# A change to a kernel

A Trainium2 kernel in Tile. Each change is traced through the code before it is run; then its result is given, and at the end why.

## The inputs

From the reference program:

~~~python
D_MODEL = 2048
BATCH = 1
SEQ = 256
DEPTH = 2
N_MIXERS = 2
N_LAYERS_A = (DEPTH + N_MIXERS - 1) // N_MIXERS
N_LAYERS_B = DEPTH // N_MIXERS
CHUNK = 64
EPS = 1e-6
A_HEADS = 8
A_DV = D_MODEL // A_HEADS
A_DK = A_DV // 2
A_QK = A_HEADS * A_DK
A_V = A_HEADS * A_DV
A_IN = 2 * A_QK + 2 * A_V + 4 * A_HEADS
B_EXPAND = 128
B_HEADS = D_MODEL // B_EXPAND
B_DK = B_EXPAND
B_DV = D_MODEL // B_HEADS
B_F = B_HEADS * B_DK
B_V = B_HEADS * B_DV
B_IN = 3 * B_F + 2 * B_V
D_FF = 5504
CONV_W = 3
kernel_name = "hybrid_mlstm_hgrn2_convglu_encoder"
_drawn_inputs = setup_inputs
def setup_inputs(seed: int = 0) -> dict:
    key = jax.random.key(seed)
    ks = jax.random.split(key, 20)
    f32 = jnp.float32
    nrm = lambda k, shape, scale: jax.random.normal(k, shape, f32) * scale
    i_bias = -3.0 + 0.1 * jax.random.normal(ks[0], (N_LAYERS_A, 2, A_HEADS), f32)
    f_bias = jnp.linspace(3.0, 6.0, A_HEADS, dtype=f32) + 0.1 * jax.random.normal(ks[1], (N_LAYERS_A, 2, A_HEADS), f32)
    b_gate = jnp.stack([i_bias[:, 0], f_bias[:, 0], i_bias[:, 1], f_bias[:, 1]], axis=1).reshape(N_LAYERS_A, 4 * A_HEADS)
    return {
        "x": jax.random.normal(ks[2], (BATCH, SEQ, D_MODEL), f32),
        "norm_mix_g": 1.0 + nrm(ks[3], (DEPTH, D_MODEL), 0.02),
        "norm_ffn_g": 1.0 + nrm(ks[4], (DEPTH, D_MODEL), 0.02),
        "mlstm_w_in": nrm(ks[5], (N_LAYERS_A, D_MODEL, A_IN), D_MODEL ** -0.5),
        "mlstm_b_gate": b_gate,
        "mlstm_head_g": 1.0 + nrm(ks[6], (N_LAYERS_A, A_V), 0.02),
        "mlstm_w_out": nrm(ks[7], (N_LAYERS_A, A_V, D_MODEL), A_V ** -0.5),
        "hgrn_w_in": nrm(ks[8], (N_LAYERS_B, D_MODEL, B_IN), D_MODEL ** -0.5),
        "hgrn_lb": nrm(ks[9], (DEPTH, B_F), 0.5),
        "hgrn_head_g": 1.0 + nrm(ks[10], (N_LAYERS_B, B_V), 0.02),
        "hgrn_w_out": nrm(ks[11], (N_LAYERS_B, B_V, D_MODEL), B_V ** -0.5),
        "ffn_w_up": nrm(ks[12], (DEPTH, D_MODEL, 2 * D_FF), D_MODEL ** -0.5),
        "ffn_conv_w": nrm(ks[13], (DEPTH, CONV_W, D_FF), CONV_W ** -0.5),
        "ffn_conv_b": nrm(ks[14], (DEPTH, D_FF), 0.02),
        "ffn_w_down": nrm(ks[15], (DEPTH, D_FF, D_MODEL), D_FF ** -0.5),
        "final_g": 1.0 + nrm(ks[16], (D_MODEL,), 0.02),
    }
def setup_inputs(seed=0):
    import zlib
    import numpy as np
    out = dict(_drawn_inputs(seed))
    spreads = {}
    factors = {'mlstm_head_g': 3.77,
     'hgrn_head_g': 21.318,
     'ffn_conv_b': 3.556,
     'final_g': 8.444,
     'norm_ffn_g': 3.522}
    for name, (base, spread) in spreads.items():
        noise = np.random.default_rng([zlib.crc32(name.encode()), seed]).standard_normal(out[name].shape)
        drawn = base * np.exp(spread * noise) if base else spread * noise
        out[name] = __import__('jax').numpy.asarray(drawn.astype(out[name].dtype))
    for name, factor in factors.items():
        out[name] = (out[name] * factor).astype(out[name].dtype)
    return out
~~~

## The kernel

This version passes the check below.

~~~python
from contextlib import ExitStack
import numpy as np
import concourse.bass as bass
import concourse.tile as tile
from concourse import mybir
F32 = mybir.dt.float32
F32R = mybir.dt.float32r
I32 = mybir.dt.int32
AF = mybir.ActivationFunctionType
ALU = mybir.AluOpType
PSUM = bass.MemoryType.PSUM
P = 128
T = 256
D = 2048
KT = D // P
FT = 5504 // P
FA = 22
FB = FT - FA
AH = 8
BH = 16
EPS = 1e-6
QSCALE = 128 ** -0.5
BIG = 1.0e4
NEG = -3.0e38
_COLS = [
    ("mix_g", 2 * KT), ("ffn_g", 2 * KT), ("a_head_g", KT), ("b_head_g", KT), ("final_g", KT),
    ("lb", 2 * KT), ("b_gate", 1), ("conv_b", 2 * FT), ("conv_w", 2 * 3 * FT),
]
OFF, _n = {}, 0
for _name, _w in _COLS:
    OFF[_name] = _n
    _n += _w
NPP = _n
STEP = 1.9
SPREAD = 2.4
LOOK = 3
RAW = 3
WB = 4
MIX = 4
FIRST = (0, 1, 2, 4, 7, 10, 13, 16)
LEVELS = (1, 2, 4, 8, 16, 32, 64)
C_ID, C_MF, C_MB, C_LV = 0, 128, 384, 640
NCST = C_LV + len(LEVELS) * P
def trunk_kernel(ctx, tc, xT, pp_d, cst_d, w_first, w_aq, w_ak, w_av, w_ao, w_aout,
                 w_bq, w_bv, w_bg, w_bout, w_up, w_down, out, mscr, stop=9):
    nc = tc.nc
    act, dve, pool, pe = nc.scalar, nc.vector, nc.gpsimd, nc.tensor
    keep = ctx.enter_context(tc.tile_pool(name="keep", bufs=1))
    wpool = ctx.enter_context(tc.tile_pool(name="wpool", bufs=1))
    ev = ctx.enter_context(tc.tile_pool(name="ev", bufs=1))
    psm = ctx.enter_context(tc.tile_pool(name="psm", bufs=4, space=PSUM))
    psa = ctx.enter_context(tc.tile_pool(name="psa", bufs=4, space=PSUM))
    pp = keep.tile([P, NPP], F32, name="pp")
    cst = keep.tile([P, NCST], F32, name="cst")
    ones = keep.tile([P, T], F32, name="ones")
    pad = keep.tile([P, 8], F32, name="pad")
    hmx = keep.tile([P, 2], F32, name="mhalf")
    hx = keep.tile([P, KT, T], F32, name="hx")
    hT = [hx[:, k] for k in range(KT)]
    ident = cst[:, C_ID:C_ID + P]
    def col(name, i):
        o = OFF[name] + i
        return pp[:, o:o + 1]
    def aux(name):
        return psa.tile([P, 512], F32, tag="aux", name=name)
    class Side:
        def __init__(self):
            self.now, self.jobs = 0.0, []
        def push(self, gen):
            self.jobs.append([gen, self.now])
        def step(self, job):
            try:
                job[1] = self.now + (next(job[0]) or STEP)
            except StopIteration:
                self.jobs.remove(job)
        def tick(self, dt):
            self.now += dt
            for job in list(self.jobs):
                if job[1] <= self.now:
                    self.step(job)
        def until(self, ready):
            while not ready():
                assert self.jobs
                for job in list(self.jobs):
                    self.step(job)
        def drain(self):
            self.until(lambda: not self.jobs)
    side = Side()
    class Chunk:
        def __init__(self, kind, src, nk, x, done, before=None, last=False):
            self.last = last
            self.kind, self.src, self.nk, self.x, self.done, self.before = kind, src, nk, x, done, before
            self.width = {"fm": 256, "tm": 512, "first": 512 + P}[kind]
    def split_weights(chunks):
        first = True
        for ch in chunks:
            total = ch.nk * ch.width
            cuts = [0]
            if ch.last and total % 1024:
                cuts.append(total % 1024)
            if first:
                cuts = [k * ch.width for k in FIRST]
            while cuts[-1] < total:
                cuts.append(min(total, cuts[-1] + 2048))
            step = ch.width if first else 1024
            for b0, b1 in zip(cuts, cuts[1:]):
                n = b1 - b0
                raw = wpool.tile([P, 2048], F32, tag="raw", bufs=RAW, name="raw")
                nc.sync.dma_start(raw[:, :n], ch.src[:, b0:b0 + n])
                if first:
                    k0, k1 = b0 // ch.width, b1 // ch.width
                    (nc.scalar if k0 < 2 else nc.sync).dma_start(hx[:, k0:k1], xT[:, k0:k1])
                    if k0 == 0:
                        nc.scalar.dma_start(pp[:, 0:KT], pp_d[:, 0:KT])
                for c0 in range(0, n, step):
                    m = min(step, n - c0)
                    wh = wpool.tile([P, 1024], F32R, tag="wh", bufs=WB, name="wh")
                    wl = wpool.tile([P, 1024], F32R, tag="wl", bufs=WB, name="wl")
                    r = raw[:, c0:c0 + m]
                    act.copy(wh[:, :m], r)
                    dve.tensor_tensor(wl[:, :m], r, wh[:, :m].bitcast(F32), ALU.subtract)
                    yield wh, wl, m // ch.width
            first = False
    def stream(chunks):
        pieces = split_weights(chunks)
        ready = []
        def fetch():
            p = next(pieces, None)
            if p is not None:
                ready.append(p)
        for _ in range(LOOK):
            fetch()
        for ch in chunks:
            if ch.before:
                ch.before()
            ps = [psm.tile([P, 512], F32, tag="mm", name="mm") for _ in range(3 if ch.kind == "first" else 2)]
            k = 0
            while k < ch.nk:
                fetch()
                wh, wl, n = ready.pop(0)
                if ch.last:
                    for f in range(2):
                        for kk in range(n):
                            x, c = ch.x(k + kk), kk * 256 + f * P
                            terms = ((wh, 0), (wl, 0), (wh, T))
                            for i, (w, o) in enumerate(terms):
                                pe.matmul(ps[f][:, 0:T], w[:, c:c + P], x[:, o:o + T], start=(k + kk == 0 and i == 0),
                                          stop=(k + kk == ch.nk - 1 and i == 2))
                    k += n
                    continue
                for kk in range(n):
                    x = ch.x(k)
                    st, sp = k == 0, k == ch.nk - 1
                    if ch.kind != "fm":
                        c = slice(kk * 512, (kk + 1) * 512)
                        for t in range(2):
                            xh, xl = x[:, t * P:(t + 1) * P], x[:, T + t * P:T + (t + 1) * P]
                            pe.matmul(ps[t], xh, wh[:, c], start=st, stop=False)
                            pe.matmul(ps[t], xh, wl[:, c], start=False, stop=False)
                            pe.matmul(ps[t], xl, wh[:, c], start=False, stop=sp)
                        if ch.kind == "first":
                            pe.matmul(ps[2], wh[:, 512:512 + P], x, start=st, stop=False)
                            pe.matmul(ps[2][:, 0:T], wl[:, 512:512 + P], x[:, 0:T], start=False, stop=sp)
                        side.tick(1.3)
                    else:
                        for f in range(len(ps)):
                            c = kk * ch.width + f * P
                            pe.matmul(ps[f], wh[:, c:c + P], x, start=st, stop=False)
                            pe.matmul(ps[f][:, 0:T], wl[:, c:c + P], x[:, 0:T], start=False, stop=sp)
                        side.tick(0.325 * len(ps))
                    k += 1
            ch.done(ps)
    def split(dst, src, gcol):
        act.activation(dst[:, 0:T], src, AF.Copy, scale=gcol)
        dve.scalar_tensor_tensor(dst[:, T:2 * T], src, gcol, dst[:, 0:T].bitcast(F32), ALU.mult, ALU.subtract)
    def fm_sum(ps, dst):
        b = ev.tile([P, T], F32, tag="b", bufs=3, name="b")
        act.copy(b, ps[:, T:2 * T])
        dve.tensor_tensor(dst, ps[:, 0:T], b, ALU.add)
    def fm_scaled(ps, R, dst, scale=None):
        fm_sum(ps, dst)
        if scale is None:
            dve.tensor_tensor(dst, dst, R, ALU.mult)
        else:
            dve.scalar_tensor_tensor(dst, dst, scale, R, ALU.mult, ALU.mult)
    def late(dst, src):
        tc.keep_in_program_order(nc.sync.dma_start(dst, src))
    class Norm:
        def __init__(self, gname, goff, final=False, first=False):
            self.first = first
            self.g, self.o, self.final = gname, goff, final
            self.xs, self.pc = [], None
        def add(self, k):
            if self.final:
                if k % 2 == 0:
                    self.xs.append(keep.tile([P, 2, T], F32, tag=f"xt{k}", name=f"hg{k}"))
                act.activation(self.xs[k // 2][:, k % 2], hT[k], AF.Copy, scale=col(self.g, self.o + k))
            else:
                t = keep.tile([P, 2 * T], F32R, tag=f"xt{k}", name=f"xt{k}")
                split(t, hT[k], col(self.g, self.o + k))
                self.xs.append(t)
            if self.first:
                return
            eng = dve if k >= KT - 2 else pool
            if k == 0:
                self.acc = ev.tile([P, T], F32, tag="acc", bufs=2, name="acc")
                eng.tensor_tensor(self.acc, hT[k], hT[k], ALU.mult)
                return
            s = ev.tile([P, T], F32, tag="sq", bufs=2, name="sq")
            eng.tensor_tensor(s, hT[k], hT[k], ALU.mult)
            if k < KT - 2 or not self.final:
                eng.tensor_tensor(self.acc, self.acc, s, ALU.add)
                s = self.acc
            if k >= (KT - 3 if self.final else KT - 1):
                if self.pc is None:
                    self.pc = [aux("pc") for _ in range(2)]
                for t in range(2):
                    pe.matmul(self.pc[t][:, 0:1], s[:, t * P:(t + 1) * P], ones[:, 0:1],
                              start=(k == KT - 3 or not self.final), stop=(k == KT - 1))
            if k == KT - 1:
                self.finish()
        def squares(self, i, mp):
            s = mp.tile([P, 4 * T], F32, tag="sq4", bufs=2, name="sq4")
            act.activation(s, hx[:, 4 * i:4 * i + 4].rearrange("p a b -> p (a b)"), AF.Square)
            if i == 0:
                self.acc4 = s
                return
            dve.tensor_tensor(self.acc4, self.acc4, s, ALU.add)
            if i == 3:
                a = self.acc4
                dve.tensor_tensor(a[:, 0:2 * T], a[:, 0:2 * T], a[:, 2 * T:4 * T], ALU.add)
                dve.tensor_tensor(a[:, 0:T], a[:, 0:T], a[:, T:2 * T], ALU.add)
                self.pc = [aux("pc") for _ in range(2)]
                for t in range(2):
                    pe.matmul(self.pc[t][:, 0:1], a[:, t * P:(t + 1) * P], ones[:, 0:1], start=True, stop=True)
                self.finish()
        def finish(self):
            self.rc = ev.tile([P, 2], F32, tag="rc", bufs=2, name="rc")
            for t in range(2):
                dve.tensor_scalar(self.rc[:, t:t + 1], self.pc[t][:, 0:1], 1.0 / D, EPS, ALU.mult, ALU.add)
            pool.tensor_tensor(self.rc, self.rc, hmx, ALU.pow)
            dg = ev.tile([P, T], F32, tag="sq", bufs=2, name="dg")
            for t in range(2):
                dve.tensor_scalar(dg[:, t * P:(t + 1) * P], ident, self.rc[:, t:t + 1], None, ALU.mult)
            self.pr = aux("pr")
            for t in range(2):
                pe.matmul(self.pr[:, t * P:(t + 1) * P], ones[:, 0:P], dg[:, t * P:(t + 1) * P], start=True, stop=True)
            self.R = ev.tile([P, T], F32, tag="R", bufs=2, name="R")
            act.copy(self.R, self.pr[:, 0:T])
        def x(self, k):
            return self.xs[k]
    def head_scale(ss, width):
        rs = ev.tile([P, 2], F32, tag="rs", bufs=6, name="rs")
        dve.tensor_scalar(rs, ss, 1.0 / width, EPS, ALU.mult, ALU.add)
        pool.tensor_tensor(rs, rs, hmx, ALU.pow)
        return rs
    def project(wsrc, nk, x, norm):
        def done(c):
            def f_(ps):
                for f in range(2):
                    k = 2 * c + f
                    if norm is not None and norm.final and c == 7:
                        dve.tensor_tensor(hT[k], hT[k], ps[f][:, 0:T], ALU.add)
                        norm.add(k)
                        continue
                    b = ev.tile([P, T], F32, tag="b", bufs=3, name="b")
                    act.copy(b, ps[f][:, T:2 * T])
                    dve.tensor_tensor(hT[k], hT[k], ps[f][:, 0:T], ALU.add)
                    dve.tensor_tensor(hT[k], hT[k], b, ALU.add)
                    if norm is not None:
                        norm.add(k)
            return f_
        return [Chunk("fm", wsrc(c), nk, x, done(c), last=(norm is not None and norm.final and c == 7))
                for c in range(8)]
    def slot(j, name, more=None):
        where = keep if j < KT else more
        return where.tile([P, 2 * T], F32R, tag=f"yt{j}", name=f"{name}{j}")
    def mlstm(norm, nxt):
        YT = [None] * KT
        H = 64
        stack, startup = ExitStack(), ExitStack()
        cp = tc.tile_pool(name="cols", bufs=1)
        box = {}
        def first_x(k):
            if k == len(norm.xs):
                norm.add(k)
            if k in (5, 9, 12, 15):
                if k == 5:
                    box["sp"] = startup.enter_context(tc.tile_pool(name="sp", bufs=1))
                norm.squares((5, 9, 12, 15).index(k), box["sp"])
                if k == 15:
                    startup.close()
            if k == 10:
                late(cst[:, 0:C_LV], cst_d[:, 0:C_LV])
                late(pp[:, KT:], pp_d[:, KT:])
            return norm.xs[k]
        def begin():
            c = stack.enter_context(cp)
            box["cc"] = c.tile([P, 2, H], F32, name="cc")
            box["emn"] = c.tile([P, 2, H], F32, name="emn")
            box["mp"] = stack.enter_context(tc.tile_pool(name="ml", bufs=1))
        def gates(ps):
            with tc.tile_pool(name="gt", bufs=1) as gp:
                R = norm.R
                gz = gp.tile([P, T], F32, name="gz")
                fm_scaled(ps, R, gz)
                dve.tensor_scalar(gz, gz, col("b_gate", 0), None, ALU.add)
                xf = gp.tile([H, T], F32, tag="xf", name="xf")
                e = gp.tile([H, T], F32, name="e")
                u = gp.tile([H, T], F32, tag="u", name="u")
                l = gp.tile([H, T], F32, tag="l", name="l")
                lf = gp.tile([H, T], F32, name="lf")
                dve.tensor_scalar(xf, gz[H:P], 0.0, None, ALU.min)
                act.activation(e, gz[H:P], AF.Abs)
                act.activation(e, e, AF.Exp, scale=-1.0)
                dve.tensor_scalar(u, e, 1.0, None, ALU.add)
                act.activation(l, u, AF.Ln)
                dve.scalar_tensor_tensor(e, u, 1.0, e, ALU.subtract, ALU.subtract)
                dve.reciprocal(u, u)
                dve.tensor_tensor(e, e, u, ALU.mult)
                dve.tensor_tensor(lf, xf, l, ALU.subtract)
                dve.tensor_tensor(lf, lf, e, ALU.add)
                B = gp.tile([H, T], F32, tag="l", name="B")
                pool.memset(B, 0.0)
                f_, b_ = slice(0, 32), slice(32, 64)
                scan = dve.tensor_tensor_scan
                scan(B[f_, 128:256], ones[f_, 128:256], lf[f_, 128:256], 0.0, ALU.mult, ALU.add)
                scan(B[f_, 126::-1], ones[f_, 0:127], lf[f_, 127:0:-1], 0.0, ALU.mult, ALU.subtract)
                scan(B[b_, 127::-1], ones[b_, 0:128], lf[b_, 127::-1], 0.0, ALU.mult, ALU.add)
                scan(B[b_, 129:256], ones[b_, 0:127], lf[b_, 128:255], 0.0, ALU.mult, ALU.subtract)
                C = gp.tile([H, T + 2], F32, name="C")
                M = gp.tile([H, T + 2], F32, tag="u", name="M")
                m = gp.tile([H, T], F32, tag="xf", name="m")
                dve.tensor_tensor(C[:, 1:T + 1], gz[0:H], B, ALU.subtract)
                dve.tensor_tensor(C[f_, 0:1], lf[f_, 0:1], B[f_, 0:1], ALU.subtract)
                dve.tensor_tensor(C[b_, T + 1:T + 2], lf[b_, T - 1:T], B[b_, T - 1:T], ALU.subtract)
                scan(M[f_, 0:T + 1], C[f_, 0:T + 1], C[f_, 0:T + 1], NEG, ALU.max, ALU.max)
                scan(M[b_, T + 1:0:-1], C[b_, T + 1:0:-1], C[b_, T + 1:0:-1], NEG, ALU.max, ALU.max)
                dve.tensor_tensor(m, B, M[:, 1:T + 1], ALU.add)
                pool.dma_start(mscr, M[:, 1:T + 1])
                def turn():
                    pt = aux("pt")
                    for t in range(2):
                        pe.transpose(pt[:, t * H:(t + 1) * H], C[:, 1 + t * P:1 + (t + 1) * P], ident[0:H, 0:H])
                        pe.transpose(pt[:, P + t * H:P + (t + 1) * H], m[:, t * P:(t + 1) * P], ident[0:H, 0:H])
                    act.copy(box["cc"], pt[:, 0:P].rearrange("p (a b) -> p a b", a=2))
                    act.activation(box["emn"], pt[:, P:2 * P].rearrange("p (a b) -> p a b", a=2), AF.Exp, scale=-1.0)
                turn()
        segs = [
            (0, 256, 0, 0, 0, cst[:, C_MF:C_MF + 256]),
            (256, 384, 1, 0, 128, cst[:, C_MF:C_MF + 128]),
            (384, 512, 0, 1, 0, cst[:, C_MB + 128:C_MB + 256]),
            (512, 768, 1, 1, 0, cst[:, C_MB:C_MB + 256]),
        ]
        def weights(hd):
            mp, cc = box["mp"], box["cc"]
            Mb = mp.tile([P, 2, T], F32, tag="Mb", bufs=2, name="Mb")
            for dr in range(2):
                r = dr * 32 + hd
                pool.dma_start(Mb[:, dr], mscr[r:r + 1].broadcast_to([P, T]))
            W = mp.tile([P, 768], F32, tag="W", bufs=2, name="W")
            for lo, hi, s, dr, t0, mk in segs:
                cs = cc[:, s, dr * 32 + hd:dr * 32 + hd + 1]
                dve.scalar_tensor_tensor(W[:, lo:hi], Mb[:, dr, t0:t0 + hi - lo], cs, mk, ALU.subtract, ALU.max)
            act.activation(W, W, AF.Exp, scale=-1.0)
            return W
        def head(st, j):
            mp, emn = box["mp"], box["emn"]
            hd = 2 * st["pr"] + j
            q, k, V, W = st["q"][j], st["k"][j], st["V"], st["W"][j]
            S = aux("S")
            for s in range(2):
                pe.matmul(S[:, s * T:(s + 1) * T], k[:, s * P:(s + 1) * P], q, start=True, stop=True)
            for lo, hi, s, dr, t0, mk in segs:
                dve.tensor_tensor(W[:, lo:hi], W[:, lo:hi], S[:, s * T + t0:s * T + t0 + hi - lo], ALU.mult)
            Wh = mp.tile([P, 768], F32R, tag="Wh", bufs=2, name="Wh")
            Wl = mp.tile([P, 768], F32R, tag="Wl", bufs=2, name="Wl")
            act.copy(Wh, W)
            dve.tensor_tensor(Wl, W, Wh.bitcast(F32), ALU.subtract)
            yield 3.9
            y = mp.tile([P, 2, T], F32, tag="y", bufs=2, name="y")
            for t, dr, terms in ((0, 0, ((0, 0),)), (0, 1, ((384, 0), (512, 1))),
                                 (1, 0, ((128, 0), (256, 1))), (1, 1, ((640, 1),))):
                pn = aux("pn")
                parts = [(w[:, o:o + P], v[:, s, j, :]) for o, s in terms for w, v in ((Wh, V[0]), (Wh, V[1]), (Wl, V[0]))]
                for i, (w, v) in enumerate(parts):
                    pe.matmul(pn[:, 0:258], w, v, start=(i == 0), stop=(i == len(parts) - 1))
                rd = mp.tile([P, 1], F32, tag="rd", bufs=4, name="rd")
                act.activation(rd, pn[:, 256:257], AF.Abs)
                dve.tensor_tensor(rd, rd, emn[:, t, dr * 32 + hd:dr * 32 + hd + 1], ALU.max)
                dve.reciprocal(rd, rd)
                if dr == 0:
                    act.activation(y[:, t], pn[:, 0:256], AF.Copy, scale=rd)
                else:
                    dve.scalar_tensor_tensor(y[:, t], pn[:, 0:256], rd, y[:, t], ALU.mult, ALU.add)
                yield 1.3
            ss = mp.tile([P, 2], F32, tag="ss", bufs=2, name="ss")
            for t in range(2):
                jk = ev.tile([P, T], F32, tag="jk", bufs=1, name="jk")
                act.activation(jk, y[:, t], AF.Square, accum_out=ss[:, t:t + 1])
            st["y"][j] = (y, head_scale(ss, 256))
        def finish(st):
            for j in range(2):
                while st["y"][j] is None:
                    yield
                y, rs = st["y"][j]
                pz = aux("pz")
                for t in range(2):
                    dve.scalar_tensor_tensor(y[:, t], y[:, t], rs[:, t:t + 1], st["sg"][:, t, j * T:(j + 1) * T],
                                             ALU.mult, ALU.mult)
                yield
                for t in range(2):
                    for v in range(2):
                        pe.transpose(pz[:, v * T + t * P:v * T + (t + 1) * P], y[:, t, v * P:(v + 1) * P], ident)
                for v in range(2):
                    i = 2 * (2 * st["pr"] + j) + v
                    YT[i] = slot(i, "ya")
                    split(YT[i], pz[:, v * T:(v + 1) * T], col("a_head_g", i))
                yield
        chunks = []
        for pr in range(AH // 2):
            st = dict(pr=pr, y=[None, None], W=[None, None])
            def done_v(ps, st=st):
                Vh = box["mp"].tile([P, 2, 2, 258], F32R, tag="Vh", bufs=1, name="Vh")
                Vl = box["mp"].tile([P, 2, 2, 258], F32R, tag="Vl", bufs=1, name="Vl")
                for t in range(2):
                    act.copy(Vh[:, t, :, 256:258], pad[:, 0:4].rearrange("p (a b) -> p a b", a=2))
                    act.copy(Vl[:, t, :, 256:258], pad[:, 4:8].rearrange("p (a b) -> p a b", a=2))
                    v, sc = ps[t].rearrange("p (a b) -> p a b", a=2), norm.rc[:, t:t + 1]
                    act.activation(Vh[:, t, :, 0:256], v, AF.Copy, scale=sc)
                    dve.scalar_tensor_tensor(Vl[:, t, :, 0:256], v, sc, Vh[:, t, :, 0:256].bitcast(F32),
                                             ALU.mult, ALU.subtract)
                st["V"] = (Vh, Vl)
            def done_q(ps, st=st):
                st["q"] = [box["mp"].tile([P, T], F32, tag="q", bufs=2, name="q") for _ in range(2)]
                for j in range(2):
                    fm_scaled(ps[j], norm.R, st["q"][j], QSCALE)
                for j in range(2):
                    st["W"][j] = weights(2 * st["pr"] + j)
            def done_k(ps, st=st):
                st["k"] = [box["mp"].tile([P, T], F32, tag="k", bufs=2, name="k") for _ in range(2)]
                for j in range(2):
                    fm_scaled(ps[j], norm.R, st["k"][j])
                    side.push(head(st, j))
            def done_o(ps, st=st):
                sg = box["mp"].tile([P, 2, 512], F32, tag="sg", bufs=1, name="sg")
                for t in range(2):
                    act.activation(sg[:, t], ps[t], AF.Sigmoid, scale=norm.rc[:, t:t + 1])
                st["sg"] = sg
                side.push(finish(st))
            def done_first(ps, done_v=done_v):
                done_v(ps[0:2])
                gates(ps[2])
            if pr == 0:
                chunks.append(Chunk("first", w_first, KT, first_x, done_first, begin))
            else:
                chunks.append(Chunk("tm", w_av[pr - 1], KT, norm.x, done_v))
            chunks.append(Chunk("fm", w_aq[pr], KT, norm.x, done_q))
            chunks.append(Chunk("fm", w_ak[pr], KT, norm.x, done_k))
            chunks.append(Chunk("tm", w_ao[pr], KT, norm.x, done_o))
        def yx(k):
            side.until(lambda: YT[k] is not None)
            return YT[k]
        def end():
            side.drain()
            stack.close()
        tail = project(lambda c: w_aout[c], KT, yx, nxt)
        tail[1].before = end
        return chunks + tail
    def hgrn(norm, nxt):
        YT = [None] * KT
        stack = ExitStack()
        box = {}
        def begin():
            mp = box["mp"] = stack.enter_context(tc.tile_pool(name="hg", bufs=1))
            late(cst[:, C_LV:], cst_d[:, C_LV:])
            lb = box["lb"] = mp.tile([P, KT], F32, name="lb")
            oml = box["oml"] = mp.tile([P, KT], F32, name="oml")
            t0 = mp.tile([P, 2, KT], F32, name="t0")
            t1 = mp.tile([P, KT], F32, name="t1")
            raw = pp[:, OFF["lb"]:OFF["lb"] + 2 * KT].rearrange("p (a b) -> p a b", a=2)
            dve.tensor_tensor(t1, raw[:, 0], raw[:, 1], ALU.max)
            for i in range(2):
                dve.tensor_tensor(t0[:, i], raw[:, i], t1, ALU.subtract)
            act.activation(t0, t0, AF.Exp)
            dve.tensor_tensor(t1, t0[:, 0], t0[:, 1], ALU.add)
            dve.reciprocal(t1, t1)
            for i in range(2):
                dve.tensor_tensor(t0[:, i], t0[:, i], t1, ALU.mult)
            dve.tensor_tensor(lb, t0[:, 0], t0[:, 1], ALU.add)
            dve.tensor_tensor(lb, lb, t0[:, 0], ALU.subtract)
            dve.tensor_scalar(oml, lb, -1.0, 1.0, ALU.mult, ALU.add)
        def blocks(z, h, a, b):
            v = z[:, 0:2 * (T + h)].rearrange("k (p x) -> k p x", p=2)[:, :, a:b]
            return v.rearrange("k p (m j) -> k m p j", j=2 * h)[:, :, :, 0:h]
        def gview(g, n, start, h):
            v = g[:, start:start + 2 * (n - 1)].rearrange("k (p x) -> k p x", p=2)[:, :, 0::2]
            return v.rearrange("k p m -> k m p").unsqueeze(3).broadcast_to([P, n // 2, 2, h])
        def take(hd, what, ps):
            mp = box["mp"]
            st = heads[hd]
            if what == 0:
                st["q"] = mp.tile([P, T], F32, tag="q", bufs=2, name="q")
                fm_scaled(ps, norm.R, st["q"], box["oml"][:, hd:hd + 1])
                st["QK"] = mp.tile([P, 1152], F32, tag="QK", bufs=2, name="QK")
                st["G"] = mp.tile([P, 768], F32, tag="G0", bufs=2, name="G")
                return
            dr = what - 1
            lb, oml = box["lb"], box["oml"]
            QZ, KZ, G = st["QK"][:, 0:512], st["QK"][:, 512:1024], st["G"]
            z = mp.tile([P, T], F32, tag="z", bufs=2, name="z")
            fm_scaled(ps, norm.R, z)
            g = G[:, dr * T:(dr + 1) * T]
            kz = KZ[:, dr * T:(dr + 1) * T]
            act.activation(g, z, AF.Sigmoid)
            act.activation(kz, z, AF.Sigmoid, scale=-1.0)
            dve.tensor_scalar(g, g, oml[:, hd:hd + 1], lb[:, hd:hd + 1], ALU.mult, ALU.add)
            pool.tensor_tensor(QZ[:, (1 - dr) * T:(2 - dr) * T], st["q"], g, ALU.mult)
            if dr == 0:
                pool.tensor_copy(G[:, 512:768], g)
            else:
                st["ks"] = mp.tile([P, T], F32, tag="ks", bufs=2, name="ks")
                pool.tensor_tensor(st["ks"], KZ[:, 0:T], KZ[:, T:2 * T], ALU.add)
                side.push(head(hd))
        def head(hd):
            mp = box["mp"]
            st = heads[hd]
            QZ, KZ = st["QK"][:, 0:640], st["QK"][:, 512:1152]
            q, ks, G = st["q"], st["ks"], st["G"]
            AT = mp.tile([P, 4, P], F32, tag="AT", bufs=2, name="AT")
            pool.memset(AT[:, 0::3], 0.0)
            def put(ps, mask):
                dve.copy_predicated(AT[:, 0::3], mask.bitcast(I32).unsqueeze(1).broadcast_to([P, 2, P]),
                                    ps[:, 0:T].rearrange("p (a b) -> p a b", a=2))
            def gather(z, h, tag):
                m = mp.tile([P, T], F32, tag=tag, bufs=MIX, name=tag)
                dve.tensor_copy(m.rearrange("k (m p j) -> k m p j", p=2, j=h), blocks(z, h, 0, T))
                return m
            km, qm = gather(KZ, 1, "km"), gather(QZ, 1, "qm")
            pd = aux("pd")
            for t in range(2):
                c = slice(t * P, (t + 1) * P)
                pe.matmul(pd[:, c], ks[:, c], q[:, c], start=True, stop=True)
            put(pd, ident)
            step = SPREAD if hd < BH - 2 else STEP
            yield step
            n = T
            for li, h in enumerate(LEVELS):
                pd = aux("pd")
                qa, ka = blocks(QZ, h, 0, T), blocks(KZ, h, 0, T)
                for t in range(2):
                    c = slice(t * P, (t + 1) * P)
                    pe.matmul(pd[:, c], km[:, c], qm[:, c], start=True, stop=True)
                dve.tensor_tensor(ka, ka, gview(G, n, 1, h), ALU.mult)
                dve.tensor_tensor(qa, qa, gview(G, n, n + 1, h), ALU.mult)
                if h < 64:
                    km, qm = gather(KZ, 2 * h, "km"), gather(QZ, 2 * h, "qm")
                    n //= 2
                    G2 = mp.tile([P, 3 * n], F32, tag=f"G{h}", bufs=2, name="G2")
                    pool.tensor_tensor(G2, G[:, 0:6 * n:2], G[:, 1:6 * n:2], ALU.mult)
                    G = G2
                put(pd, cst[:, C_LV + li * P:C_LV + (li + 1) * P])
                yield step
            pd = aux("pd")
            pe.matmul(pd[:, 0:P], KZ[:, 0:P], QZ[:, T + P:2 * T], start=True, stop=True)
            pe.matmul(pd[:, P:T], KZ[:, T + P:2 * T], QZ[:, 0:P], start=True, stop=True)
            act.copy(AT[:, 1:3], pd[:, 0:T].rearrange("p (a b) -> p a b", a=2))
            yield
            while "V" not in st["qd"]:
                yield
            V, j = st["qd"]["V"], hd % 4
            py = aux("py")
            y = mp.tile([P, T], F32, tag="y", bufs=4, name="y")
            ss = mp.tile([P, 2], F32, tag="ss", bufs=2, name="ss")
            for t in range(2):
                c = slice(t * P, (t + 1) * P)
                for s in range(2):
                    pe.matmul(py[:, c], AT[:, 2 * s + t], V[:, s, j * P:(j + 1) * P], start=(s == 0), stop=(s == 1))
            act.copy(y, py[:, 0:T])
            for t in range(2):
                jk = ev.tile([P, T], F32, tag="jk", bufs=1, name="jk")
                act.activation(jk[:, 0:P], y[:, t * P:(t + 1) * P], AF.Square, accum_out=ss[:, t:t + 1])
            st["y"] = (y, head_scale(ss, 128))
        def finish(qd, four):
            for j in range(4):
                hd = 4 * qd + j
                while "y" not in heads[hd]:
                    yield
                y, rs = heads[hd]["y"]
                for t in range(2):
                    c = slice(t * P, (t + 1) * P)
                    dve.scalar_tensor_tensor(y[:, c], y[:, c], rs[:, t:t + 1], four["sg"][:, t, j * P:(j + 1) * P],
                                             ALU.mult, ALU.mult)
                yield
                pz = aux("pz")
                for t in range(2):
                    c = slice(t * P, (t + 1) * P)
                    pe.transpose(pz[:, c], y[:, c], ident)
                YT[hd] = slot(hd, "yb")
                split(YT[hd], pz[:, 0:T], col("b_head_g", hd))
        heads = [dict() for _ in range(BH)]
        chunks = []
        for qd in range(BH // 4):
            four = dict()
            def done_v(ps, four=four):
                four["V"] = box["mp"].tile([P, 2, 512], F32, tag="V", bufs=1, name="V")
                for t in range(2):
                    act.activation(four["V"][:, t], ps[t], AF.Copy, scale=norm.rc[:, t:t + 1])
            def done_g(ps, four=four, qd=qd):
                sg = four["sg"] = box["mp"].tile([P, 2, 512], F32, tag="sg", bufs=1, name="sg")
                for t in range(2):
                    act.activation(sg[:, t], ps[t], AF.Sigmoid, scale=norm.rc[:, t:t + 1])
                    dve.scalar_tensor_tensor(sg[:, t], ps[t], norm.rc[:, t:t + 1], sg[:, t], ALU.mult, ALU.mult)
                side.push(finish(qd, four))
            for i in range(6):
                if i == 3:
                    chunks.append(Chunk("tm", w_bv[qd], KT, norm.x, done_v))
                def done_i(ps, i=i, qd=qd):
                    for f in range(2):
                        r = 2 * i + f
                        take(4 * qd + r // 3, r % 3, ps[f])
                chunks.append(Chunk("fm", w_bq[6 * qd + i], KT, norm.x, done_i, begin if not chunks else None))
            for j in range(4):
                heads[4 * qd + j]["qd"] = four
            chunks.append(Chunk("tm", w_bg[qd], KT, norm.x, done_g))
        def yx(k):
            side.until(lambda: YT[k] is not None)
            return YT[k]
        def end():
            side.drain()
            stack.close()
        tail = project(lambda c: w_bout[c], KT, yx, nxt)
        tail[1].before = end
        return chunks + tail
    def ffn(layer, norm, nxt):
        stack = ExitStack()
        box = {}
        chunks = []
        def begin():
            box["mp"] = stack.enter_context(tc.tile_pool(name="ff", bufs=1))
        def done_up(f, i, GT):
            def go(ps):
                mp, R = box["mp"], norm.R
                a = mp.tile([P, T], F32, tag="a", bufs=2, name="a")
                v = mp.tile([P, T], F32, tag="v", bufs=2, name="v")
                c = mp.tile([P, T], F32, tag="c", bufs=2, name="c")
                fm_scaled(ps[0], R, a)
                fm_scaled(ps[1], R, v)
                cw = [col("conv_w", (layer * 3 + w) * FT + f) for w in range(3)]
                dve.tensor_scalar(c, a, cw[1], col("conv_b", layer * FT + f), ALU.mult, ALU.add)
                dve.scalar_tensor_tensor(c[:, 1:T], a[:, 0:T - 1], cw[0], c[:, 1:T], ALU.mult, ALU.add)
                dve.scalar_tensor_tensor(c[:, 0:T - 1], a[:, 1:T], cw[2], c[:, 0:T - 1], ALU.mult, ALU.add)
                act.activation(c, c, AF.Gelu)
                dve.tensor_tensor(c, c, v, ALU.mult)
                g = slot(i, "g", mp)
                act.copy(g[:, 0:T], c)
                dve.tensor_tensor(g[:, T:2 * T], c, g[:, 0:T].bitcast(F32), ALU.subtract)
                GT.append(g)
            return go
        for part, (f0, nf) in enumerate(((0, FA), (FA, FB))):
            GT = []
            for i in range(nf):
                chunks.append(Chunk("fm", w_up[layer, f0 + i], KT, norm.x, done_up(f0 + i, i, GT),
                                    begin if f0 + i == 0 else None))
            chunks += project(lambda c: w_down[layer, c][:, f0 * 256:(f0 + nf) * 256], nf,
                              lambda k, GT=GT: GT[k], nxt if part else None)
        return chunks, stack.close
    pool.memset(ones, 1.0)
    pool.memset(hmx, -0.5)
    pool.memset(pad, 0.0)
    pool.memset(pad[:, 0:4:2], 1.0)
    idle = aux("idle")
    for _ in range(8):
        pe.matmul(idle[:, 0:P], ones[:, 0:P], ones[:, 0:P], start=True, stop=True)
    n0, n1, n2, n3 = Norm("mix_g", 0, first=True), Norm("ffn_g", 0), Norm("mix_g", KT), Norm("ffn_g", KT)
    nf = Norm("final_g", 0, final=True)
    chunks = mlstm(n0, n1)
    if stop > 1:
        c, close0 = ffn(0, n1, n2)
        chunks += c
    if stop > 2:
        c = hgrn(n2, n3)
        b = c[0].before
        def swap():
            close0()
            b()
        c[0].before = swap
        chunks += c
    if stop > 3:
        c, close1 = ffn(1, n3, nf)
        chunks += c
    stream(chunks)
    side.drain()
    if stop > 3:
        order = ((0, pool), (2, dve), (3, dve), (1, pool), (4, dve), (5, dve), (6, dve), (7, dve))
        for n, (c, eng) in enumerate(order):
            r = (nf.R if eng is pool else nf.pr[:, 0:T]).unsqueeze(1).broadcast_to([P, 2, T])
            eng.tensor_tensor(nf.xs[c], nf.xs[c], r, ALU.mult)
            (nc.sync if n % 2 else nc.scalar).dma_start(out[c], nf.xs[c])
        close1()
    else:
        for c in range(KT // 2):
            nc.sync.dma_start(out[c], hx[:, 2 * c:2 * c + 2])
        if stop == 2:
            close0()
def _cols(w, width):
    K, N = w.shape
    v = w.reshape(K // P, P, N // width, width).transpose(2, 1, 0, 3)
    return np.ascontiguousarray(v).reshape(N // width, P, (K // P) * width)
def _pcol(v):
    return np.asarray(v).reshape(-1, P).T
def _constants():
    c = np.zeros((P, NCST), np.float32)
    s, t = np.arange(P)[:, None], np.arange(P)[None, :]
    c[:, C_ID:C_ID + P] = s == t
    c[:, C_MF:C_MF + P] = np.where(s > t, BIG, 0.0)
    c[:, C_MB + P:C_MB + 2 * P] = np.where(s < t, BIG, 0.0)
    for i, h in enumerate(LEVELS):
        c[:, C_LV + i * P:C_LV + (i + 1) * P] = (s // (2 * h) == t // (2 * h)) & (s // h != t // h)
    return c
def layout(x, norm_mix_g, norm_ffn_g, mlstm_w_in, mlstm_b_gate, mlstm_head_g, mlstm_w_out, hgrn_w_in, hgrn_lb,
           hgrn_head_g, hgrn_w_out, ffn_w_up, ffn_conv_w, ffn_conv_b, ffn_w_down, final_g):
    A = np.asarray
    wa, wb = A(mlstm_w_in)[0], A(hgrn_w_in)[0]
    wg = np.zeros((D, P), np.float32)
    bg = np.zeros((P, 1), np.float32)
    for i, r in enumerate((0, 64, 32, 96)):
        wg[:, r:r + AH] = wa[:, 6144 + i * AH:6144 + (i + 1) * AH]
        bg[r:r + AH, 0] = A(mlstm_b_gate)[0, i * AH:(i + 1) * AH]
    up = A(ffn_w_up).reshape(2, KT, P, 2, FT, P).transpose(0, 4, 2, 1, 3, 5)
    qfb = np.stack([wb[:, o:o + 2048].reshape(D, BH, P) for o in (0, 6144, 8192)], axis=2).reshape(D, 3 * 2048)
    parts = dict(mix_g=_pcol(norm_mix_g), ffn_g=_pcol(norm_ffn_g), a_head_g=_pcol(mlstm_head_g),
                 b_head_g=_pcol(hgrn_head_g), final_g=_pcol(final_g), lb=_pcol(hgrn_lb), b_gate=bg,
                 conv_b=_pcol(ffn_conv_b), conv_w=_pcol(ffn_conv_w))
    return dict(
        xT=np.ascontiguousarray(A(x)[0].T.reshape(KT, P, T).transpose(1, 0, 2)),
        pp=np.ascontiguousarray(np.concatenate([parts[n] for n, _ in _COLS], axis=1)),
        cst=_constants(),
        w_first=np.concatenate([wa[:, 2048:2560].reshape(KT, P, 512), wg.reshape(KT, P, P)], axis=2)
        .transpose(1, 0, 2).reshape(P, KT * (512 + P)),
        w_aq=_cols(wa[:, 0:1024], 256), w_ak=_cols(wa[:, 1024:2048], 256),
        w_av=_cols(wa[:, 2560:4096], 512), w_ao=_cols(wa[:, 4096:6144], 512),
        w_aout=_cols(A(mlstm_w_out)[0], 256),
        w_bq=_cols(qfb, 256),
        w_bv=_cols(wb[:, 2048:4096], 512), w_bg=_cols(wb[:, 4096:6144], 512),
        w_bout=_cols(A(hgrn_w_out)[0], 256),
        w_up=np.ascontiguousarray(up).reshape(2, FT, P, KT * 256),
        w_down=np.stack([_cols(A(ffn_w_down)[i], 256) for i in range(2)]),
    )
def build(nc, ins, out_shape=(KT // 2, P, 2, T), **kw):
    ap = {k: nc.dram_tensor("in_" + k, a.shape, mybir.dt.from_np(a.dtype), kind="ExternalInput").ap()
          for k, a in ins.items()}
    out = nc.dram_tensor("out", out_shape, F32, kind="ExternalOutput").ap()
    mscr = nc.dram_tensor("mscr", (64, T), F32, kind="Internal").ap()
    with tile.TileContext(nc, schedule_with_timeline_sim=True) as tc:
        with ExitStack() as ctx:
            trunk_kernel(ctx, tc, ap["xT"], ap["pp"], ap["cst"], ap["w_first"], ap["w_aq"], ap["w_ak"], ap["w_av"],
                         ap["w_ao"], ap["w_aout"], ap["w_bq"], ap["w_bv"], ap["w_bg"],
                         ap["w_bout"], ap["w_up"], ap["w_down"], out, mscr, **kw)
def kernel(**inputs):
    import concourse.bacc as bacc
    from concourse.bass_utils import run_bass_kernel_spmd
    ins = layout(**inputs)
    nc = bacc.Bacc("TRN2", target_bir_lowering=False, num_devices=1)
    build(nc, ins)
    r = run_bass_kernel_spmd(nc, [{"in_" + k: a for k, a in ins.items()}], core_ids=[0])
    got = r.results[0]["out"]
    return np.ascontiguousarray(got.transpose(0, 2, 1, 3).reshape(D, T).T).reshape(1, T, D)
~~~

## The check

Each version is built for the chip and then run in the instruction-level simulator with its race detector on. The run must end, and the outputs must be finite and agree with the reference within bounds. A version can fail by a data race, a semaphore race, a deadlock, NaN or inf, wrong values, a read of memory that it has not written, or a refusal by the build. The simulator fills memory that was never written with NaN and refuses most reads of bytes that still belong to an earlier tile. Tile gives a tile its slot at its first write; tiles of one tag take their slots in the order in which the code first writes them, while other ready work may be reordered; a deadlock over slots is found when the kernel is built. The race detector takes semaphore waits and drains, with what follows from them, as order. Queue order serves between TensorE's matmuls and transposes, except in the row-tile case below; on another engine it does not order a compute instruction's write after an earlier compute instruction's read, whatever the distance. It also counts as data races, when nothing orders them, two engines on one PSUM bank and 32-partition quadrant, reads included; two matmuls from different row tiles of one tiling mode into one bank and quadrant; and two Pool instructions in which different Q7 cores both read or both write the same 16 partitions, the cores being counted from each operand's start partition. A wait on an engine's compute instruction covers its earlier compute instructions. Most reads of SBUF or PSUM bytes last written under another tensor's name are refused, padding included.

## Change 1, to the kernel above

~~~diff
--- before.py
+++ after.py
@@ -36,11 +36,12 @@
 LOOK = 3
 RAW = 3
 WB = 4
-MIX = 4
+MIX = 6
 FIRST = (0, 1, 2, 4, 7, 10, 13, 16)
-LEVELS = (1, 2, 4, 8, 16, 32, 64)
+HALF = 64
+LEVELS = (1, 2, 4, 8, 16, 32, HALF)
 C_ID, C_MF, C_MB, C_LV = 0, 128, 384, 640
-NCST = C_LV + len(LEVELS) * P
+NCST = C_LV + (len(LEVELS) - 1) * HALF
 def trunk_kernel(ctx, tc, xT, pp_d, cst_d, w_first, w_aq, w_ak, w_av, w_ao, w_aout,
                  w_bq, w_bv, w_bg, w_bout, w_up, w_down, out, mscr, stop=9):
     nc = tc.nc
@@ -527,40 +528,53 @@
             st = heads[hd]
             QZ, KZ = st["QK"][:, 0:640], st["QK"][:, 512:1152]
             q, ks, G = st["q"], st["ks"], st["G"]
-            AT = mp.tile([P, 4, P], F32, tag="AT", bufs=2, name="AT")
-            pool.memset(AT[:, 0::3], 0.0)
-            def put(ps, mask):
-                dve.copy_predicated(AT[:, 0::3], mask.bitcast(I32).unsqueeze(1).broadcast_to([P, 2, P]),
-                                    ps[:, 0:T].rearrange("p (a b) -> p a b", a=2))
+            AT = mp.tile([P, 4, P], F32, tag="AT", bufs=1, name="AT")
+            AD = mp.tile([P, 2, HALF], F32, tag="AD", bufs=2, name="AD")
             def gather(z, h, tag):
                 m = mp.tile([P, T], F32, tag=tag, bufs=MIX, name=tag)
                 dve.tensor_copy(m.rearrange("k (m p j) -> k m p j", p=2, j=h), blocks(z, h, 0, T))
                 return m
-            km, qm = gather(KZ, 1, "km"), gather(QZ, 1, "qm")
-            pd = aux("pd")
-            for t in range(2):
-                c = slice(t * P, (t + 1) * P)
-                pe.matmul(pd[:, c], ks[:, c], q[:, c], start=True, stop=True)
-            put(pd, ident)
+            def product(pd, k, q, flip=0):
+                for b in range(4):
+                    o, c = b % 2 * HALF, b // 2 * HALF
+                    e = b ^ flip
+                    pe.matmul(pd[o:o + HALF, c:c + HALF], k[:, b * HALF:(b + 1) * HALF], q[:, e * HALF:(e + 1) * HALF],
+                              start=True, stop=True)
+            def both(ps):
+                return ps.rearrange("p (a b) -> p a b", a=2)
             step = SPREAD if hd < BH - 2 else STEP
+            mask = [cst[:, C_LV + i * HALF:C_LV + (i + 1) * HALF].bitcast(I32).unsqueeze(1).broadcast_to([P, 2, HALF])
+                    for i in range(6)]
+            ms, n = [(gather(KZ, 1, "km"), gather(QZ, 1, "qm"))], T
             yield step
-            n = T
             for li, h in enumerate(LEVELS):
-                pd = aux("pd")
                 qa, ka = blocks(QZ, h, 0, T), blocks(KZ, h, 0, T)
-                for t in range(2):
-                    c = slice(t * P, (t + 1) * P)
-                    pe.matmul(pd[:, c], km[:, c], qm[:, c], start=True, stop=True)
                 dve.tensor_tensor(ka, ka, gview(G, n, 1, h), ALU.mult)
                 dve.tensor_tensor(qa, qa, gview(G, n, n + 1, h), ALU.mult)
-                if h < 64:
-                    km, qm = gather(KZ, 2 * h, "km"), gather(QZ, 2 * h, "qm")
+                if h < HALF:
+                    ms.append((gather(KZ, 2 * h, "km"), gather(QZ, 2 * h, "qm")))
                     n //= 2
                     G2 = mp.tile([P, 3 * n], F32, tag=f"G{h}", bufs=2, name="G2")
                     pool.tensor_tensor(G2, G[:, 0:6 * n:2], G[:, 1:6 * n:2], ALU.mult)
                     G = G2
-                put(pd, cst[:, C_LV + li * P:C_LV + (li + 1) * P])
+                if li == 2:
+                    pd = aux("pd")
+                    for i in (2, 1, 0):
+                        product(pd[:, (i + 1) * P:(i + 2) * P], *ms[i])
+                    product(pd[:, 0:P], ks, q)
+                    act.copy(AD, both(pd[:, 0:P]))
+                    for i in range(3):
+                        dve.copy_predicated(AD, mask[i], both(pd[:, (i + 1) * P:(i + 2) * P]))
                 yield step
+            pd = aux("pd")
+            for i in (6, 5, 4, 3):
+                product(pd[:, (i - 3) * P:(i - 2) * P], *ms[i], i == 6)
+            for i in (3, 4, 5):
+                dve.copy_predicated(AD, mask[i], both(pd[:, (i - 3) * P:(i - 2) * P]))
+            src = both(pd[:, 3 * P:4 * P])
+            for o in (0, HALF):
+                act.copy(AT[o:o + HALF, 0::3, HALF - o:P - o], src[o:o + HALF])
+                act.copy(AT[o:o + HALF, 0::3, o:o + HALF], AD[o:o + HALF])
             pd = aux("pd")
             pe.matmul(pd[:, 0:P], KZ[:, 0:P], QZ[:, T + P:2 * T], start=True, stop=True)
             pe.matmul(pd[:, P:T], KZ[:, T + P:2 * T], QZ[:, 0:P], start=True, stop=True)
@@ -715,8 +729,9 @@
     c[:, C_ID:C_ID + P] = s == t
     c[:, C_MF:C_MF + P] = np.where(s > t, BIG, 0.0)
     c[:, C_MB + P:C_MB + 2 * P] = np.where(s < t, BIG, 0.0)
-    for i, h in enumerate(LEVELS):
-        c[:, C_LV + i * P:C_LV + (i + 1) * P] = (s // (2 * h) == t // (2 * h)) & (s // h != t // h)
+    for i, h in enumerate(LEVELS[:-1]):
+        same = (s // (2 * h) == t // (2 * h)) & (s // h != t // h)
+        c[:, C_LV + i * HALF:C_LV + (i + 1) * HALF] = same[:, :HALF] | same[:, HALF:]
     return c
 def layout(x, norm_mix_g, norm_ffn_g, mlstm_w_in, mlstm_b_gate, mlstm_head_g, mlstm_w_out, hgrn_w_in, hgrn_lb,
            hgrn_head_g, hgrn_w_out, ffn_w_up, ffn_conv_w, ffn_conv_b, ffn_w_down, final_g):
~~~

### Trace

1. The hunks.
- Constants: `MIX` goes 4→6 (slots of tags `km`, `qm`). `HALF = 64`. `NCST` = 640 + 6·64 = 1024.
- `head`, tiles: `AT` goes to bufs 1, `AD` [P,2,64] is new with bufs 2, and the Pool memset and `put` go.
- `product`: four 64×64 matmuls into an `aux` tile.
- Level loop: gathers are kept in `ms`. Products for levels 0–2 and the diagonal are written at `li == 2`, those for levels 3–6 after the loop. Four ScalarE copies fill `AT`.
- `_constants`: six masks, each 64 wide.

2. SBUF growth in pool `hg`, per partition: `km` and `qm` gain 2·2·1024 = +4096 B, `AT` loses 2048 B, `AD` adds 2·512 = +1024 B. In `keep`, `cst` shrinks from 1536 to 1024 columns, −2048 B. The net is +1024 B. That is small, and the total cannot be formed.

3. Masks. For h ≤ 32, 2h ≤ 64 divides 64, so `same` is nonzero only where s//64 == t//64. The OR of the halves gives row s its own block's columns t mod 64. Mask i = 5 ends at 640 + 384 = 1024 = `NCST`. `late(cst[:, C_LV:], ...)` in `begin` writes all six before any head reads them.

4. `product` geometry. b = 0..3 gives (o,c) = (0,0), (64,0), (0,64), (64,64).
- `pd[p, t*64+j]` = Σ k[t*128+p]·q[t*128+64·(p//64)+j], which is the diagonal 64-block of time tile t. This matches `both` (a = t) and the mask.
- lhsT is [128,64], starting at partition 0, so every matmul is in one row tile. The outputs start at partition 0 or 64, as column tiles.
- The Trainium skill, "PSUM — Partial Sum Buffer", states that different column tiles may share a bank, that row tiles may not, and that `first_mm` clears bits and not data. Every matmul has `start=True, stop=True` on its own block of partitions and columns, so earlier results survive.
- Columns run up to (6−3+1)·128 = 512, which is one bank. All 128 partitions × 512 columns are written before being read.

5. Values.
- Gather i is taken at the same point as before: `ms[0]` before the loop, `ms[li+1]` after the multiplies of level li. The old code paired mask li with that same gather. `ms` has entries 0..6.
- `act.copy(AD, ...)` puts the whole `ks·q` block in `AD`. Off-diagonal pairs within a 64-block each differ at exactly one level h ≤ 32, so masks 0–5 overwrite all of them and leave only the diagonal from `ks·q`.
- Level 64 uses `flip` = True, so e = b^1. For o = 0, rows 0–63 meet q 64–127 and go to `AT[0:64, 0::3, 64:128]`, which is `HALF-o:P-o`. For o = 64 they go to columns 0:64.
- The `AD` copies fill `o:o+64`. `AT[:,0]` and `AT[:,3]` are therefore fully written without the memset, and `AT[:,1:3]` is written as before.
- Copies keep equal start partitions. `copy_predicated` has SBUF operands at partition 0 and one PSUM input. ScalarE and VectorE reads of one `pd` tile are serialised by Tile.

6. Slot lifetimes in one head. Call the segments between yields S0..S8.
- S0 writes g0, S1 g1, S2 g2, S3 g3 and then reads g0–g2. S4 writes g4, S5 g5, S6 g6, S7 writes none, and S8 reads g3–g6.
- The peak is four live slots per tag. g3 lives from S3 to S8.
- With 6 slots, a second overlapping head can add only two gathers before it needs a release whose matmuls are written later in the program.

7. Do heads overlap, and by how much? An `fm` chunk ticks 16·0.65 = 10.4, a `tm` chunk 16·1.3 = 20.8.
- Heads are pushed at r = 2, 5, 8, 11, that is chunks i = 1 (f=0), 2, 4, 5. The pushes fall at t0, t0+10.4, t0+52 and t0+62.4.
- With step 2.4 and tick 0.65, a step takes four ticks (2.6), since 1.95 < 2.4. Sixteen ticks is four steps.
- A runs S0 at tick 1, S1 at 5, S2 at 9 and S3 at 13. B runs S0 at tick 17, the same tick as A's S4, and A comes first in the job list.

8. First pair (heads 0, 1). The `w_bv` chunk follows at tick 1.3, so a step is two ticks. The lag holds at four segments. Write order of `km`:
- Tick 17: A4, B0. Live: A3, A4, B0 = 3.
- Next: A5, B1 → 5 live.
- Next: A6 → 6 live. Then B2 is the seventh.
- A3–A6 are released only after A's S8 matmuls. B0 and B1 are released only after B's S3 matmuls.

9. Is the seventh write a cycle? Tile fixes the order of first writes within a tag and may reorder other ready work, so B2 can wait while A proceeds. What A still needs:
- S7: two VectorE multiplies, with no `km` write because `h < HALF` is false.
- S8: an `aux` slot for `pd`. In tag order the `aux` tiles are A's S3 `pd`, then B's S3 `pd` (written with A's S7), then A's S8 `pd`.
- B's S3 `pd` is first written by `product(..., *ms[2])` because of the order `(2, 1, 0)`, and `ms[2]` is B2.
- A's S8 `pd` must therefore be first written after B's S3 `pd`, which needs B2, which needs a `km` slot. The A slots are freed only by matmuls into A's S8 `pd`. B0 and B1 are freed only by matmuls into B's S3 `pd`, whose first write waits for B2.

10. Recheck the alignment behind step 9.
- `chunks.append(w_bv)` at i == 3 precedes chunk 3, so it lies directly after chunk 2, whose `done` pushed B at f=1 (r = 5).
- A's S3 ran at tick 13, with its next step due 2.4 later. Tick 16 is only 1.95 later, so it is not due. The first 1.3 tick gives 3.25, so A runs S4 and B runs S0.
- After that both step every two ticks: (A5,B1), (A6,B2), (A7,B3), (A8,B4).
- In B's S3 the `pd` products are traced one step before A's S8. The six slots hold A3, A4, B0, A5, B1, A6, in tag order.
- No other instruction reads those six. The cycle stands on every schedule.

11. Remaining places. `AT` with bufs 1 makes B's S8 copies wait for A's `py` matmuls. These need V, which finishes with the `w_bv` chunk. A's S8 falls inside that chunk, at tick 9 of 16, and B's S8 at eight ticks later, after `done_v`, so this is plausible. `AD` with bufs 2 holds A and B together. No race, unwritten read or wrong value was found.

12. Weighing. Values, PSUM use and operands close in steps 3–5. The slot cycle of steps 8–10 arises at heads 0 and 1: seven gathers are needed against `MIX = 6`, with the `aux` tag order tying B2 ahead of A's releasing matmuls. A slot deadlock is found at build, before anything runs. An SBUF overflow from +1 KiB is possible but less likely. The forecast is a deadlock.

Verdict before the run: it deadlocks (chance of passing: 9 in 100).

### Result

The version deadlocked.

~~~text
DeadlockException: Deadlock detected!
Tile km_10900 (needed by I-10901, InstTensorCopy from kernel.py::535) is waiting for a slot of tag 'km' (without tag= or offset=, a tile's tag is its name) of pool 'hg' (bufs=6); all of that tag's slots are held by km_10754, km_10828, km_10836, km_10860, km_10868, km_10892.
Tile qm_10902 (needed by I-10903, InstTensorCopy from kernel.py::535) is waiting for a slot of tag 'qm' (without tag= or offset=, a tile's tag is its name) of pool 'hg' (bufs=6); all of that tag's slots are held by qm_10756, qm_10830, qm_10838, qm_10862, qm_10870, qm_10894.
Tile QK_11235 (needed by I-11243, InstActivation from kernel.py::517) is waiting for a slot of tag 'QK' (without tag= or offset=, a tile's tag is its name) of pool 'hg' (bufs=2); all of that tag's slots are held by QK_10540, QK_10654.
Tile q_11344 (needed by I-11347, InstTensorTensor from kernel.py::180) is waiting for a slot of tag 'q' (without tag= or offset=, a tile's tag is its name) of pool 'hg' (bufs=2); all of that tag's slots are held by q_10649, q_11230.
Tile z_11488 (needed by I-11491, InstTensorTensor from kernel.py::180) is waiting for a slot of tag 'z' (without tag= or offset=, a tile's tag is its name) of pool 'hg' (bufs=2); all of that tag's slots are held by z_11237, z_11333.
Tile mm_11510 (needed by I-11518, InstMatmult from kernel.py::159) is waiting for a slot of tag 'mm' (without tag= or offset=, a tile's tag is its name) of pool 'psm' (bufs=4); all of that tag's slots are held by mm_11248, mm_11351, mm_11352, mm_11509.
Tile wh_11543 (needed by I-11545, InstTensorCopy from kernel.py::121) is waiting for a slot of tag 'wh' (without tag= or offset=, a tile's tag is its name) of pool 'wpool' (bufs=4); all of that tag's slots are held by wh_11381, wh_11409, wh_11439, wh_11511.
[cut]
~~~

## Trying a fix

Steps 8 to 10 found this fault. Tag 'km' has bufs=6: km_10754, 10828, 10836, 10860, 10868 and 10892 are A3, A4, B0, A5, B1 and A6, and km_10900 is B2. The 'qm' line mirrors it. Releasing A3 and A4 at `li == 4` breaks the cycle without extra SBUF.

~~~diff
--- before.py
+++ after.py
@@ -566,11 +566,16 @@
                     for i in range(3):
                         dve.copy_predicated(AD, mask[i], both(pd[:, (i + 1) * P:(i + 2) * P]))
+                if li == 4:
+                    pd = aux("pd")
+                    for i in (4, 3):
+                        product(pd[:, (i - 3) * P:(i - 2) * P], *ms[i])
+                    for i in (3, 4):
+                        dve.copy_predicated(AD, mask[i], both(pd[:, (i - 3) * P:(i - 2) * P]))
                 yield step
             pd = aux("pd")
-            for i in (6, 5, 4, 3):
-                product(pd[:, (i - 3) * P:(i - 2) * P], *ms[i], i == 6)
-            for i in (3, 4, 5):
-                dve.copy_predicated(AD, mask[i], both(pd[:, (i - 3) * P:(i - 2) * P]))
-            src = both(pd[:, 3 * P:4 * P])
+            for i in (6, 5):
+                product(pd[:, (i - 5) * P:(i - 4) * P], *ms[i], i == 6)
+            dve.copy_predicated(AD, mask[5], both(pd[:, 0:P]))
+            src = both(pd[:, P:2 * P])
             for o in (0, HALF):
                 act.copy(AT[o:o + HALF, 0::3, HALF - o:P - o], src[o:o + HALF])
~~~

A's S5 now reads A3 and A4 before B1 is written. At B2 the live tiles are A5, A6, B0, B1 and B2; B3 makes six, which fits `MIX = 6`. The last pair, with a lag above five, stays below that. Each head takes one more `aux` tile, filled and read within one segment. The remaining risks are a PSUM refusal, the single `AT` slot, and SBUF, where a count from the printed tiles leaves only about 448 B of 208 KiB. Chance of passing: 83 in 100.

The patched version passed the check.

The run confirms that the slot cycle is gone and that six slots each of `km` and `qm`, one slot of `AT` and the SBUF total suffice; it does not confirm the forecast's 448 B left, and the patched version was not run on a chip. The patch cures the fault for the check. It gives up part of the batching: the group for levels 3–6 becomes two, with one more `aux` tile per head.

## Why change 1 failed

The rule is the check's: first writes of one tag keep their code order, so a blocked `km` write also holds back the `aux` tile whose first write reads that gather, and with it every later first write of `aux`, while other ready work may be reordered. A cycle over slots is found when the kernel is built. The original kernel read each gather one segment after writing it, so `MIX = 4` sufficed.

On a chip. The build stops while the instructions are being ordered, so no program exists and nothing reaches a chip.

The trace in hindsight. The cause was the right one. Steps 8–10 decided it by counting the seventh `km` tile and closing the cycle through the `aux` order; the message confirms six holders on both `km` and `qm`.

Step 11 miscounts in "B's S8 at eight ticks later": the `w_bv` chunk has only 16 ticks and the next chunk ticks by 0.65, so B's S8, due 2.4 after B's S7 at tick 15, falls on the second tick of that next chunk, nine ticks after A's S8 at tick 9. It is still after `done_v`, so the step's conclusion holds.

Step 2 says that the total cannot be formed, but the printed tiles give it: with each tile padded to a multiple of 32 B per partition, `keep`, `wpool`, `ev` and `hg` together take 212,544 B, which is 448 B below 208 KiB.

The patched version settles the doubts over space and over `AT`: it keeps `MIX = 6`, the `AD` tiles and `AT` with bufs 1, and it passed.

To carry over. When a change moves the readers of tagged tiles later in a job that is interleaved with its copies, list the first writes of that tag across the overlapping jobs and count them against `bufs`. Then check that the releasing readers do not sit behind the blocked write in another tag's first-write order.
